# A change to a kernel

A Trainium2 kernel in raw Bass. Each change is traced through the code before it is run; then its result is given, and at the end why.

## The inputs

From the reference program:

~~~python
D_MODEL = 1024
BATCH = 1
SEQ = 256
DEPTH = 1
CHUNK = 64
Q_BLOCK = 128
EPS = 1e-6
FOX_HEADS = 4
FOX_DIM = 128
GDN_HEADS = 4
GDN_DK = 128
GDN_DV = 128
GDN_CONV = 4
SB_HEADS = 4
SB_DIM = 128
MEM_TOKENS = 256
MEM_HEADS = 4
MEM_DIM = 128
D_FF = 2816
FFN_CONV = 3
N_BRANCH = 3
FOX_W = FOX_HEADS * FOX_DIM
GDN_KW = GDN_HEADS * GDN_DK
GDN_VW = GDN_HEADS * GDN_DV
SB_W = SB_HEADS * SB_DIM
MEM_W = MEM_HEADS * MEM_DIM
IN_SPLITS = (
    FOX_W, FOX_W, FOX_W, FOX_HEADS,
    GDN_KW, GDN_KW, GDN_VW, GDN_HEADS, GDN_HEADS, GDN_VW,
    SB_W, SB_W, SB_W,
    N_BRANCH * D_MODEL,
)
N_IN = sum(IN_SPLITS)
D_MIX = D_MODEL
N_ATTN_HEADS = 8
ATTN_HEAD_DIM = 64
D_ATTN = N_ATTN_HEADS * ATTN_HEAD_DIM
D_POOL = D_MIX - D_ATTN
POOL_WINDOWS = (2, 4, 8, 16)
N_POOL_GROUPS = len(POOL_WINDOWS)
POOL_GROUP_DIM = D_POOL // N_POOL_GROUPS
D_IN = 3 * D_ATTN + D_POOL
MOBA_BLOCK = 256
MOBA_TOPK = 3
Q_CHUNK = 32
N_MEM = 256
XA_HEADS = 4
XA_HEAD_DIM = D_MODEL // XA_HEADS
def setup_inputs(seed=0):
    out = dict(first_inputs(seed))
    for name, value in second_inputs(seed + 1).items():
        if name != "x":
            out[name + "_2"] = value
    return out
def setup_inputs(seed=0):
    import zlib
    import numpy as np
    out = dict(_drawn_inputs(seed))
    spreads = {}
    factors = {'norm_mix': 3.277,
     'fox_qnorm': 8.0,
     'fox_knorm': 8.0,
     'gdn_onorm': 6.936,
     'gate_bias': 8.0,
     'norm_xq': 8.0,
     'norm_mem': 8.0,
     'mq_norm': 8.0,
     'mk_norm': 8.0,
     'norm_ffn': 12.602,
     'ffn_conv_b': 24.774,
     'ffn1_pre_g_2': 64.0,
     'ffn1_post_g_2': 64.0,
     'mix_pre_g_2': 48.081,
     'pool_scale_2': 56.432,
     'mix_post_g_2': 54.945,
     'xa_pre_g_2': 8.0,
     'mem_g_2': 6.633,
     'xa_post_g_2': 63.22,
     'ffn2_pre_g_2': 64.0,
     'ffn2_post_g_2': 64.0}
    for name, (base, spread) in spreads.items():
        noise = np.random.default_rng([zlib.crc32(name.encode()), seed]).standard_normal(out[name].shape)
        drawn = base * np.exp(spread * noise) if base else spread * noise
        out[name] = __import__('jax').numpy.asarray(drawn.astype(out[name].dtype))
    for name, factor in factors.items():
        out[name] = (out[name] * factor).astype(out[name].dtype)
    return out
~~~

## The kernel

This version passes the check below. Parts that the changes do not touch are left out, as marked.

~~~python
from contextlib import ExitStack
import numpy as np
import concourse.bass as bass
from concourse import mybir
F32 = mybir.dt.float32
F32R = mybir.dt.float32r
ALU = mybir.AluOpType
ACT = mybir.ActivationFunctionType
AX_X = mybir.AxisListType.X
P = 128
T = 256
NT = T // P
D = 1024
KD = D // P
HD = 128
NH = 4
DFF = 2816
KF = DFF // P
EPS = 1e-6
NEG = -1e30
CH = 64
RING = 3
LEAD = 2
BRANCHES = (2, 0, 1)
FQ, FK, FV, FF = 0, 512, 1024, 1536
GQ = 1540
GB = GQ + 3 * 512
GA = GB + 4
GZ = GA + 4
SQ = GZ + 512
SK, SV = SQ + 512, SQ + 1024
GATES = SQ + 3 * 512
def param_columns():
    col, n = {}, 0
    for name, rows in [("norm_mix", 8), ("norm_xq", 8), ("norm_mem", 8), ("norm_ffn", 8), ("ffn1_pre_g_2", 8),
                       ("mix_pre_g_2", 8), ("xa_pre_g_2", 8), ("mem_g_2", 8), ("ffn2_pre_g_2", 8),
# ... lines 37 to 46 left out
class Plan:
    def __init__(self):
        self.steps, self.number, self.engine = [], {}, {}
        self.count = {"pe": 0, "act": 0, "dve": 0, "pool": 0}
        self.norm_base, self.chunks, self.bank_read, self.bank_wait, self.ready, self.fresh = {}, [], {}, {}, {}, {}
    def add(self, engine, name, *args):
        self.count[engine] += 1
        self.steps.append((engine, name, args))
        self.number[(name, *args)] = self.count[engine]
        self.engine[name] = engine
    def take(self, user, banks, reader):
        self.bank_wait[user] = [r for r in dict.fromkeys(self.bank_read.get(b) for b in banks) if r]
        for b in banks:
            self.bank_read[b] = reader
def build_chunks(w):
# ... lines 62 to 70 left out
    def wide(name, c0, x, evac, banks=None, **k):
        out.append(dict(kind="W", srcs=[((0, 256), kpn(w[name][:, c0:c0 + 256]))], x=x, banks=banks or two_banks(), evac=evac, **k))
    def vals(name, c0, x, evac, banks=None, halves=(0, 1), **k):
        banks = banks or two_banks()
# ... lines 75 to 77 left out
    def rows(name, n, x, evac, base, order=None):
        for nth, j in enumerate(order or range(n)):
            out.append(dict(kind="R", j=j, first=nth == 0, last=nth == n - 1,
                            srcs=[((0, 1024), kpn(w[name][256 * j:256 * j + 256, :]))],
                            x=x, banks=tuple(range(base, base + 4)), evac=evac if nth == n - 1 else None, name=name))
# ... lines 83 to 110 left out
    def xa_k(i, banks=None):
        wide("xa_wkv_2", 256 * i, "m2", "add", banks, to="xk", i=i)
    def xa_v(i, banks=None):
# ... lines 114 to 118 left out
    def ffn(f, gate, up, down, c_up, evac, base):
        for i in range(KF // 2):
            left = KF // 2 - 1 - i
            if f == 0:
                b = 2 * (left % 4)
                cols(gate, 256 * i, "x", (b,), None, f=f, i=i, part="gate")
                cols(up, c_up + 256 * i, "x", (b + 1,), "ffn", f=f, i=i, part="up")
            else:
                b = 4 * ((left + f - 1) % 2)
                wide(gate, 256 * i, "x", "gate", (b, b + 1), f=f, i=i, part="gate")
                wide(up, c_up + 256 * i, "x", "ffn", (b + 2, b + 3), f=f, i=i, part="up")
        rows(down, KF // 2, "h%d" % f, evac, base)
# ... lines 131 to 152 left out
def build_plan(chunks):
    pl = Plan()
    pl.chunks = chunks
# ... lines 156 to 175 left out
    def split(c):
        if c < n:
            pl.add("act", "hi", c)
            pl.add("dve", "lo", c)
    def mm(c, early=True, mid=(), keep=False):
# ... lines 181 to 183 left out
        elif ch["x"] in ("x", "m1", "m2"):
            pl.ready[c], pl.fresh[c] = [], ready[ch["x"]]
# ... lines 186 to 196 left out
        if ch["kind"] in "AWOS":
            if "f" in ch:
                reader = ("cd", ch["i"]) if ch["f"] == 0 else ("ua" if ch["part"] == "up" else "ga", ch["f"], ch["i"])
            else:
                reader = end[ev]
            pl.take(("mm", c, 0), ch["banks"], reader)
        elif ch["kind"] == "V" and ch["half"] == 0:
            pl.take(("mm", c, 0), ch["banks"], ("copy", c + 1))
        elif ch["kind"] == "R" and ch["first"]:
# ... lines 206 to 208 left out
            for t in range(NT):
                pl.take(("mm", c, t), ch["banks"][2 * t:2 * t + 2], end[chunks[e]["evac"]][:1] + (e, t))
# ... lines 211 to 261 left out
    def norm_after(c):
        return {"w_out": "norm_xq", "w_mo": "norm_ffn", "w_down": "ffn1_pre_g_2", "ffn1_w_down_2": "mix_pre_g_2",
# ... lines 264 to 275 left out
            pl.add("dve", "nd", name, t)
    def fill_and_turn(c, name, base):
        pl.add("act", "hi", c + LEAD)
        mm(c, early=False, keep=True)
        norm_turn(name, base)
        pl.add("dve", "add", c)
        pl.add("dve", "lo", c + LEAD)
# ... lines 283 to 292 stand in the diff
        for n, job in enumerate(jobs):
            links.append([("pe", "hn_sum", job), ("act", "hn_r", job), ("dve", "hn_mul", job)]
                         + [("act", "hn_sq", after) for after in jobs[n + 1:n + 2]])
        return links
    def gdn(t):
        c = [[("pe", "g_dec", t), ("dve", "g_mask", t), ("act", "g_exp", t)],
             [("pe", "g_kk", t), ("dve", "g_m", t), ("pool", "g_eye", t)],
# ... lines 300 to 351 left out
    if not any(chain is b for chain in side):
# ... lines 353 to 358 left out
    if not any(chain is b for chain in side):
# ... lines 360 to 387 left out
        c += 2
    for q in range(4):
        pl.add("dve", "mix", q)
        pl.add("act", "mixh", q)
        pl.add("dve", "mixl", q)
    ready["x"] = ("mixl",)
    pl.add("pool", "mem_load")
    mm(c)
    mm(c + 1)
    mm(c + 2)
    norm_scale("norm_mem")
    side.append([[lambda: norm_turn("norm_mem", 0, "m1")]])
    mm(c + 3)
    c += 4
    mm(c)
    mm(c + 1)
    c += 2
    norm_turn("norm_xq", 4)
    side.append(hn("mk0", "mk1"))
    pl.add("pool", "mem2_load")
    for _ in range(2):
# ... lines 409 to 427 left out
    fill_and_turn(c, "norm_ffn", 0)
# ... lines 429 to 442 left out
    norm_turn("mix_pre_g_2", 4)
# ... lines 444 to 456 left out
    for g in range(4):
        pl.take(("pl_mm", g), (2 + g % 2,), ("pl_l", g))
# ... lines 459 to 497 left out
def two_blocks_kernel(nc, w, out):
    chunks = build_chunks(w)
    plan = build_plan(chunks)
    COL, n_first, n_cols = param_columns()
    with ExitStack() as fixed:
# ... lines 503 to 508 left out
        xhl = sb("xhl", [P, KD, 2, T], F32R)
        xh, xl = xhl[:, :, 0, :], xhl[:, :, 1, :]
        ident = sb("ident", [P, P])
# ... lines 512 to 566 left out
        m2hl = sb("m2hl", [P, KD, 2, T], F32R, stack=r2p)
        m2h, m2l = m2hl[:, :, 0, :], m2hl[:, :, 1, :]
        xk_ = sb("xk_", [P, KD, T], stack=r2p)
# ... lines 570 to 572 left out
        mhl = sb("mhl", [P, KD, 2, T], F32R, stack=r2)
# ... lines 574 to 591 left out
        qk_ = sb("qk_", [P, KD, T], stack=r5)
        bv_ = sb("bv_", [P, NT, 512], stack=r5)
        y5h = sb("y5h", [P, KD, T], F32R, stack=r5)
        y5l = sb("y5l", [P, KD, T], F32R, stack=r5)
# ... lines 596 to 599 left out
        r5.close()
        r2p.close()
        dist = cmask
        def row_banks(c, t):
            b = chunks[c]["banks"][2 * t]
            return banks[:, b:b + 2, :].rearrange("p a b -> p (a b)")
        def pool_bank(g):
            return bank(2 + g % 2)[:, 0:T]
        def turned(name, k):
            return bank(plan.norm_base[name] + k // 2)[:, (k % 2) * T:(k % 2 + 1) * T]
        banks = fixed.enter_context(nc.psum_tensor("banks", [P, 8, 512], F32))
        def bank(i):
            return banks[:, i, :]
        def sem(name):
            return fixed.enter_context(nc.semaphore(name))
        pe_done, act_done, dve_done, pool_done = (sem(s) for s in ("pe_done", "act_done", "dve_done", "pool_done"))
        DONE = {"pe": pe_done, "act": act_done, "dve": dve_done, "pool": pool_done}
        raw_in = [sem(f"raw_in{i}") for i in range(RING)]
        x_in, par_in, gate_in, mem_in, mem2_in, gains_in, pw_in, out_done = (
            sem(s) for s in ("x_in", "par_in", "gate_in", "mem_in", "mem2_in", "gains_in", "pw_in", "out_done"))
        act_link, dve_link, pool_link = sem("act_link"), sem("dve_link"), sem("pool_link")
        def at(name, *args):
            return plan.number[(name, *args)]
# ... lines 623 to 628 left out
        LAST_ROWS = {"norm_xq": last["w_out"], "norm_ffn": last["w_mo"], "ffn1_pre_g_2": last["w_down"],
                     "mix_pre_g_2": last["ffn1_w_down_2"], "xa_pre_g_2": last["w_out_2"], "ffn2_pre_g_2": last["xa_wo_2"]}
        NORM_BEFORE = {"norm_xq": "norm_mem", "mem_g_2": "norm_xq", "norm_ffn": "mem_g_2", "ffn1_pre_g_2": "norm_ffn"}
        LAST_NORM = {last["ffn1_w_down_2"]: "ffn1_pre_g_2", last["w_out_2"]: "mix_pre_g_2", last["xa_wo_2"]: "xa_pre_g_2",
# ... lines 633 to 638 left out
                       if (ch.get("to") == to or ch["evac"] == to) and (i is None or ch.get("i") == i))
        def pair(f, i):
            cg, cu = (c for c, ch in enumerate(chunks) if ch.get("f") == f and ch.get("i") == i)
            return cg, cu
        def run(e, engine, steps):
            n = 0
# ... lines 645 to 651 stand in the diff
        def gate_row(i):
            return gates[0:4, i, :]
        W2, E2, GBR, EBR = gates[0:4, 0:2, :], gates[0:4, 2:4, :], gate_row(4), gate_row(5)
        SP2, BETA, GLOG, TAIL, ETAIL, EGC, BEGC = gates[0:4, 6:8, :], *(gate_row(i) for i in range(8, 14))
        R12 = gates[0:12, 14, :]
        prow = gates[:, 0:3, 0:P]
# ... lines 658 to 664 left out
        NORM = {"norm_mix": (x, xh, xl), "norm_xq": (x, xh, xl), "norm_ffn": (x, xh, xl), "norm_mem": (memx, mh, ml),
                "ffn1_pre_g_2": (x, xh, xl), "mix_pre_g_2": (x, xh, xl), "xa_pre_g_2": (x, xh, xl),
# ... lines 667 to 669 left out
        def pcolumn(name, i=0):
            return pcol[:, COL[name] + i:COL[name] + i + 1]
        HN = {}
        for i in range(2):
# ... lines 674 to 676 left out
            HN[f"go{i}"] = (gq_[:, s, :], gKb, gVb, 4, pcolumn("gdn_onorm"), 1.0 / HD, 1.0, gz_[:, s, :])
            HN[f"fq{i}"] = (fq_[:, s, :], S1, PT1, 6, gsc, 1.0 / HD, 1.0, None)
            HN[f"fk{i}"] = (fk_[:, s, :], S1, PT1, 6, pcolumn("fox_knorm"), 1.0 / HD, 1.0, None)
            HN[f"mq{i}"] = (mq_[:, s, :], S2[0], PT2[0], 4, pcolumn("mq_norm"), 1.0 / HD, 1.0, None)
            HN[f"mk{i}"] = (mk_[:, s, :], S2[0], PT2[0], 4, pcolumn("mk_norm"), 1.0 / HD, 1.0, None)
# ... lines 682 to 708 left out
        def _(sp):
            sp.dma_start(x[:, :, :], w["x"].rearrange("(t p) d -> p t d", p=P)).then_inc(x_in, 16)
            sp.dma_start(prow, w["params"].rearrange("(j r) c -> r j c", r=P)).then_inc(par_in, 16)
            for c, ch in enumerate(chunks):
# ... lines 713 to 715 left out
                if c >= RING:
                    sp.wait_ge(dve_done, at("lo", c - RING))
                for (a, b), src in ch["srcs"]:
                    dst = raw[c % RING][:, 0:src.shape[1] * width(ch)].rearrange("p (k n) -> p k n", n=width(ch))
                    sp.dma_start(dst[:, :, a:b], src).then_inc(raw_in[c % RING], 16)
# ... lines 721 to 725 left out
        def _(pool):
# ... lines 727 to 731 left out
            def select(outp, inp, pattern, base, cm, fill, op=ALU.is_ge):
                return pool.affine_select(out=outp, in_=inp, pattern=pattern, compare_op=op, fill=fill,
                                          base=base, channel_multiplier=cm)
            def consts():
                link(pool.memset(ident[:, :], 0.0))
                link(select(ident[:, :], ident[:, :], [[-1, P]], 0, 1, 1.0, ALU.not_equal))
                link(pool.memset(ones[:, :], 1.0))
                pool.memset(eps, EPS).then_inc(pool_done, 1)
            def consts2():
# ... lines 741 to 760 left out
                small_block = ident[:, :]
                for l in range(6):
# ... lines 763 to 766 left out
                    ins = pool.tensor_tensor(lev[:, l, :], big, small_block, ALU.subtract)
# ... lines 768 to 771 left out
            def heads_apart():
                pool.wait_ge(dve_done, at("rows3"))
                for first, row in ((32, cf), (64, gc)):
                    ins = pool.tensor_tensor(picks[first:first + 4, :, :], sel, row.unsqueeze(1).to_broadcast([4, NH, T]), ALU.mult)
                ins.then_inc(pool_done, 1)
            def g_eye(t):
# ... lines 778 to 780 left out
                eye = ident[:, :].unsqueeze(1).to_broadcast([P, NH, P])
                pool.tensor_copy(gX[:, :, :], eye)
                pool.tensor_copy(gY[:, :, :], eye).then_inc(pool_done, 1)
            def l_mask(t, l):
# ... lines 785 to 791 left out
                pool.tensor_tensor(gMs[l % 2][:, :, :], gM[:, :, :], lev[:, l, :].unsqueeze(1).to_broadcast([P, NH, P]),
                                   ALU.mult).then_inc(pool_done, 1)
            def mem_load():
                pool.wait_ge(dve_done, at("mixl", 3))
                pool.dma_start(memx[:, :, :], w["mem"].rearrange("(t p) d -> p t d", p=P)).then_inc(mem_in, 16)
                pool.memset(small[:, 60:61], 0.0).then_inc(pool_done, 1)
            def gain_load(i):
# ... lines 799 to 805 stand in the diff
            def mem2_load():
                pool.wait_ge(dve_done, at("nd", "norm_mem", 1))
# ... lines 808 to 814 stand in the diff
                on_diagonal = dist[:, :].rearrange("p (a b) -> p a b", a=3)[:, 0:3:2, :]
                link(select(on_diagonal, on_diagonal, [[0, 2], [-1, P]], 0, 1, -NEG))
                link(pool.iota(rcnt[:, :, 0:16], [[0, 4], [1, 16]], 1, 0, allow_small_or_imprecise_dtypes=True))
                for g in range(4):
                    pool.memset(rcnt[:, g, 16:T], 1.0 / (2 << g))
                    ins = pool.tensor_scalar(rcnt[:, g, 0:16], rcnt[:, g, 0:16], float(2 << g), None, ALU.min)
# ... lines 821 to 823 left out
        def _(pe):
            def params():
                pe.wait_ge(par_in, 16)
                pe.wait_ge(pool_done, at("consts"))
                for j in range(3):
                    ins = pe.transpose(bank(3)[:, j * P:(j + 1) * P], prow[:, j, :], ident[:, :])
                ins.then_inc(pe_done, 1)
            def mm(c, part):
                ch = chunks[c]
                slot, (Xh, Xl), b = c % RING, XHL[ch["x"]], ch["banks"]
                if part == 0:
                    pe.wait_ge(dve_done, at("lo", c))
                    for step in plan.ready[c]:
                        pe.wait_ge(DONE[plan.engine[step[0]]], at(*step))
                for t in (part, 1) if ch["kind"] == "R" and part == 0 else (part,):
                    for step in plan.bank_wait.get(("mm", c, t), []):
                        pe.wait_ge(DONE[plan.engine[step[0]]], at(*step))
                n = width(ch)
                wh, wl = (t[slot][:, :].rearrange("p (k n) -> p k n", n=n) for t in (whi, wlo))
                if ch["kind"] in "SA":
                    if ch["kind"] == "S":
                        cols_, o = slice(0, P), bank(b[0])[:, 0:T]
                        ks = range(4 * part, 4 * part + 4)
                    else:
# ... lines 848 to 863 stand in the diff
                        for m in range(2):
                            ins = pe.matmul(bank(b[m])[:, 0:T], wl[:, k, m * P:(m + 1) * P], Xh[:, k, :], start=False,
                                            stop=(k == KD - 1), skip_group_check=True)
                elif ch["kind"] == "O":
                    for m in range(2):
                        o = (2 * part + m) * P
                        for k in range(NH):
                            for i, (a, v) in enumerate(((wh, Xh), (wh, Xl), (wl, Xh))):
                                ins = pe.matmul(bank(b[part])[:, m * T:(m + 1) * T], a[:, k, o:o + P], v[:, k, :],
                                                start=(k == 0 and i == 0), stop=(k == NH - 1 and i == 2))
# ... lines 874 to 881 stand in the diff
                                                start=(k == 0 and i == 0), stop=(k == KD - 1 and i == 2))
                else:
                    if ch["name"] == "w_out" and part == 0:
                        pe.wait_ge(dve_done, at("mixl", ch["j"]))
                    for half in range(2):
                        t, q = (part, half) if ch["last"] else (half, part)
# ... lines 888 to 892 left out
                                                    a[:, kk, nb * 512:(nb + 1) * 512],
                                                    start=(ch["first"] and kk == 0 and i == 0),
                                                    stop=(ch["last"] and kk == 1 and i == 2))
                ins.then_inc(pe_done, 1)
            def nt(name, j):
                src = xs1 if name == "norm_mix" else xs
                pe.wait_ge(dve_done, at("nd", name, 1))
                for step in plan.bank_wait[("nt", name, j)]:
                    pe.wait_ge(DONE[plan.engine[step[0]]], at(*step))
                for k in range(2):
                    for t in range(NT):
                        kt = 2 * j + k
                        ins = pe.transpose(bank(plan.norm_base[name] + j)[:, k * T + t * P:k * T + (t + 1) * P],
                                           src[:, t, kt * P:(kt + 1) * P], ident[:, :])
                ins.then_inc(pe_done, 1)
            def rows0p():
                pe.wait_ge(dve_done, at("rows0"))
                for i in range(3):
                    ins = pe.matmul(bank(4 + i // 2)[0:4, (i % 2) * T:(i % 2 + 1) * T], ident[0:12, 4 * i:4 * i + 4], R12,
                                    start=True, stop=True)
                ins.then_inc(pe_done, 1)
            def rows6():
                pe.wait_ge(dve_done, at("rows5"))
                pe.wait_ge(dve_done, at("params_c"))
                for t in range(NT):
                    for j, row in enumerate((BETA, BEGC, ETAIL)):
                        o = (t * 3 + j) * 4
                        ins = pe.transpose(bank(4)[:, o:o + 4], row[:, t * P:(t + 1) * P], ident[0:4, 0:4])
                ins.then_inc(pe_done, 1)
            def hn_sum(job):
                dst, sq, rr, b, *_ = HN[job]
                pe.wait_ge(act_done, at("hn_sq", job))
# ... lines 925 to 931 stand in the diff
                    pe.wait_ge(dve_done, at("hn_mul", HN_BEFORE[job]))
                pe.matmul(bank(b), ones[:, :], flat(sq[:]), start=True, stop=True).then_inc(pe_done, 1)
            def g_dec(t):
                pe.wait_ge(dve_done, at("hn_mul", "gk1"))
                pe.wait_ge(pool_done, at("consts2"))
                if t:
# ... lines 938 to 950 left out
            def g_turn(t):
                pe.wait_ge(dve_done, at("g_m", t))
                s = slice(t * P, (t + 1) * P)
                for b, src in ((4, gk_), (5, gv_)):
                    for h in range(NH):
                        ins = pe.transpose(bank(b)[:, h * P:(h + 1) * P], src[:, h, s], ident[:, :])
                ins.then_inc(pe_done, 1)
            def l_u(t, l):
# ... lines 959 to 964 left out
                for h in range(NH):
                    o = bank(4)[:, h * P:(h + 1) * P]
                    if l == 0:
                        ins = pe.transpose(o, gMs[0][:, h, :], ident[:, :])
# ... lines 969 to 1046 left out
            def pt(kind, h):
# ... lines 1048 to 1052 left out
                for kb in range(2):
                    for t in range(NT):
                        if kind in ("fox", "moba"):
                            if kb <= t:
                                o = slice((kb + t) * P, (kb + t + 1) * P)
                                ins = pe.transpose(bank(b)[:, o], s_[:, o], ident[:, :])
                            continue
                        ins = pe.transpose(bank(b)[:, kb * T + t * P:kb * T + (t + 1) * P],
                                           s_[:, t * T + kb * P:t * T + (kb + 1) * P], ident[:, :])
# ... lines 1062 to 1099 left out
            def pl_mm(g):
# ... lines 1101 to 1103 left out
                for step in plan.bank_wait[("pl_mm", g)]:
                    pe.wait_ge(DONE[plan.engine[step[0]]], at(*step))
# ... lines 1106 to 1108 left out
        def _(act):
# ... lines 1110 to 1115 left out
            def tables(phase):
                ins = nc.scalar.preload_act_table_set(LOG_EXP)
                act.activation(small[:, 59:60], eps, ACT.Copy).then_inc(act_done, 1)
            def hi(c):
# ... lines 1120 to 1122 left out
                act.activation(whi[c % RING][:, :], raw[c % RING][:, :], ACT.Copy).then_inc(act_done, 1)
            def ns(name, t):
                src, junk = NORM[name][0], (xs1 if name == "norm_mix" else xs)
                if name == "norm_mix":
                    act.wait_ge(x_in, 16)
                elif name == "norm_mem":
                    act.wait_ge(mem_in, 16)
                elif name == "mem_g_2":
                    act.wait_ge(mem2_in, 16)
                if name in ("norm_xq", "norm_ffn", "ffn1_pre_g_2"):
                    act.wait_ge(dve_done, at("resid", LAST_ROWS[name], t))
                elif name in LAST_ROWS:
                    act.wait_ge(dve_done, at("post2", LAST_ROWS[name], t))
                if name in NORM_BEFORE:
                    act.wait_ge(pe_done, at("nt", NORM_BEFORE[name], 3))
                act.activation(junk[:, t, :], src[:, t, :], ACT.Square, accum_out=ms[:, t:t + 1]).then_inc(act_done, 1)
            def nr(name, t):
# ... lines 1140 to 1154 stand in the diff
                act.activation(EBR, GBR, ACT.Exp, scale=-1.0)
                link(act.activation(E2, W2, ACT.Abs))
                link(act.activation(E2, E2, ACT.Exp, scale=-1.0))
                act.activation(E2, E2, ACT.Ln, bias=1.0).then_inc(act_done, 1)
            def rows4():
                act.wait_ge(dve_done, at("rows3"))
                act.activation(EGC, gc[:, :], ACT.Exp)
                act.activation(ETAIL, TAIL, ACT.Exp).then_inc(act_done, 1)
            def cv_mul(c):
# ... lines 1164 to 1166 left out
                for m in range(2):
                    ins = act.activation(dst[:, 2 * (i % 2) + m, :], bank(chunks[c]["banks"][0])[:, m * T:(m + 1) * T], ACT.Copy,
                                         scale=pcolumn("gdn_conv", 3 * 12 + 2 * i + m))
# ... lines 1170 to 1175 left out
            def copy(c):
                ch = chunks[c]
                act.wait_ge(pe_done, at("mm", c, 1))
                for t in range(NT):
                    ins = act.activation(TO[ch["to"]][:, t, :], bank(ch["banks"][t]), ACT.Copy)
                ins.then_inc(act_done, 1)
            def gzs():
# ... lines 1183 to 1185 left out
                act.activation(small[:, 59:60], eps, ACT.Copy).then_inc(act_done, 1)
            def gsig(br):
                g = gates[:, 8 * br:8 * br + 8, :]
                act.wait_ge(dve_done, at("add", chunk_of("gate", 11)))
                for f in range(8):
                    ins = act.activation(g[:, f, :], g[:, f, :], ACT.Sigmoid, bias=pcolumn("gate_bias", 8 * br + f))
# ... lines 1192 to 1197 left out
            def hn_r(job):
# ... lines 1199 to 1202 left out
                link(act.activation(flat(rr[:]), bank(b), ACT.Ln, bias=eps, scale=inv))
                act.activation(flat(rr[:]), flat(rr[:]), ACT.Exp, scale=-0.5).then_inc(act_done, 1)
# ... lines 1205 to 1208 left out
            def g_kb(t):
                act.wait_ge(pe_done, at("g_turn", t))
                act.wait_ge(dve_done, at("rows7"))
                for h in range(NH):
                    act.activation(gKb[:, h, :], bank(4)[:, h * P:(h + 1) * P], ACT.Copy, scale=gcols[:, t, 1, h:h + 1])
                    ins = act.activation(gKt[:, h, :], bank(4)[:, h * P:(h + 1) * P], ACT.Copy, scale=gcols[:, t, 2, h:h + 1])
                ins.then_inc(act_done, 1)
            def l_uc(t, l):
                act.wait_ge(pe_done, at("l_u", t, l))
                act.activation(gU[:, :, :], per_head(bank(4)), ACT.Copy).then_inc(act_done, 1)
            def g_w(t):
                act.wait_ge(pe_done, at("g_uw", t))
                act.activation(gU[:, :, :], per_head(bank(5)), ACT.Copy).then_inc(act_done, 1)
# ... lines 1222 to 1224 left out
            def r_oc(t, j):
                act.wait_ge(pe_done, at("r_o", t, j))
                s = slice(t * P + j * CH, t * P + (j + 1) * CH)
                act.activation(gq_[:, :, s], bank(5)[:, 0:NH * CH].rearrange("p (h e) -> p h e", h=NH), ACT.Copy).then_inc(act_done, 1)
            def ex(kind, h):
# ... lines 1230 to 1234 left out
                src = s_ if kind in ("fox", "moba") else bank(b)
                for t in range(NT):
                    ins = act.activation(s_[:, span(kind, t)], src[:, span(kind, t)], ACT.Exp, bias=nm[:, t:t + 1],
                                         scale=f, accum_out=rs[:, t:t + 1])
                ins.then_inc(act_done, 1)
            def pc(kind, h):
# ... lines 1241 to 1245 left out
                act.activation(pt_[:, 0:n], bank(b)[:, 0:n], ACT.Copy).then_inc(act_done, 1)
            def oc(kind, h):
                s_, pt_, b, *_ = lane(kind, h)
                act.wait_ge(pe_done, at("pv", kind, h))
                if kind == "fox":
                    ins = act.activation(fq_[:, h, :], bank(b)[:, 0:T], ACT.Copy)
                elif kind == "mem":
                    ins = act.activation(y2h[:, h, :], bank(b)[:, 0:T], ACT.Copy)
                elif kind == "moba":
                    r = slice(64 * (h % 2), 64 * (h % 2) + 64)
                    ins = act.activation(y5h[r, h // 2, :], bank(b)[r, 0:T], ACT.Copy)
                else:
                    ins = act.activation(y5h[:, 2 * h:2 * h + 2, :], bank(b).rearrange("p (a b) -> p a b", a=2), ACT.Copy)
                ins.then_inc(act_done, 1)
            def z_e(h):
# ... lines 1261 to 1267 left out
                act.activation(S1[:, 0:n], bank(6)[:, 0:n], ACT.Copy, scale=f)
                link(act.activation(PT1[:, 0:n], bank(6)[:, 0:n], ACT.Abs, scale=f))
                link(act.activation(PT1[:, 0:n], PT1[:, 0:n], ACT.Exp, scale=-1.0))
# ... lines 1271 to 1274 left out
            def z_oc(h):
                act.wait_ge(pe_done, at("z_o", h))
                act.activation(sq_[:, h, :], bank(6)[:, 0:T], ACT.Copy).then_inc(act_done, 1)
            def yh(br):
# ... lines 1279 to 1282 left out
                act.activation(ybh[br][:, :, :], (fq_, gq_, sq_)[br][:, :, :], ACT.Copy).then_inc(act_done, 1)
            def mixh(q):
                act.wait_ge(dve_done, at("mix", q))
                act.activation(xh[:, 2 * q:2 * q + 2, :], gates[:, 2 * q:2 * q + 2, :], ACT.Copy).then_inc(act_done, 1)
            def ca(i):
# ... lines 1288 to 1291 left out
                for a, c in enumerate((cg, cu)):
                    for m in range(2):
                        f = a * KF + 2 * i + m
                        ins = act.activation(CA[i % 2][:, a, m * T:(m + 1) * T], bank(chunks[c]["banks"][0])[:, m * T:(m + 1) * T],
                                             ACT.Identity, scale=pcolumn("ffn_conv", 2 * 2 * KF + f), bias=pcolumn("ffn_conv_b", f))
# ... lines 1297 to 1304 left out
                else:
                    act.wait_ge(dve_done, at("ga", f, i))
                    ins = act.activation(SG[i % 2][:, :], CA[i % 2][:, 0, :], ACT.Silu)
                ins.then_inc(act_done, 1)
            def fh(f, i):
                act.wait_ge(dve_done, at("fm", f, i))
                act.activation(hh[:, 2 * i:2 * i + 2, :], mat(SG[i % 2]), ACT.Copy).then_inc(act_done, 1)
            def post1(c, t):
                act.wait_ge(pe_done, at("mm", c, t))
                act.wait_ge(pe_done, at("nt", LAST_NORM[c], 3))
                act.activation(xs[:, t, :], row_banks(c, t), ACT.Square, accum_out=ms[:, t:t + 1]).then_inc(act_done, 1)
            def post_r(c, t):
                link(act.activation(rn[:, t:t + 1], ms[:, t:t + 1], ACT.Ln, bias=eps, scale=1.0 / D))
                act.activation(rn[:, t:t + 1], rn[:, t:t + 1], ACT.Exp, scale=-0.5).then_inc(act_done, 1)
            def pl_h(g):
                act.wait_ge(pe_done, at("pl_mm", g))
                act.activation(y5h[:, 4 + g, :], pool_bank(g), ACT.Copy, scale=pcolumn("pool_scale_2", g)).then_inc(act_done, 1)
            run(act, "act", locals())
        @block.vector
        def _(dve):
# ... lines 1325 to 1329 left out
            def lo(c):
                dve.wait_ge(act_done, at("hi", c))
                dve.tensor_tensor(wlo[c % RING][:, :], raw[c % RING][:, :], whi[c % RING][:, :], ALU.subtract).then_inc(dve_done, 1)
            def params_c():
                dve.wait_ge(pe_done, at("params"))
                link(dve.tensor_copy(pcol[:, :], bank(3)[:, 0:3 * P]))
                dve.tensor_scalar(gsc, pcolumn("fox_qnorm"), float(HD) ** -0.5, None, ALU.mult).then_inc(dve_done, 1)
            def nd(name, t):
# ... lines 1338 to 1350 stand in the diff
            def rows1():
                dve.wait_ge(pe_done, at("rows0p"))
                dve.wait_ge(gate_in, 16)
                dve.tensor_copy(GBR, bank(4)[0:4, 0:T])
                dve.tensor_scalar(W2[:, 1, :], bank(4)[0:4, T:2 * T], dtb, None, ALU.add)
                dve.tensor_scalar(W2[:, 0, :], bank(5)[0:4, 0:T], fbias, -1.0, ALU.add, ALU.mult).then_inc(dve_done, 1)
            def rows3():
# ... lines 1358 to 1362 left out
                dve.tensor_scalar(SP2[:, 0, :], SP2[:, 0, :], -1.0, None, ALU.mult)
                link(dve.tensor_scalar(GLOG, SP2[:, 1, :], ealog, -1.0, ALU.mult, ALU.mult))
                one = ones[0:4, 0:1]
                dve.tensor_tensor_scan(cf[:, :], one.to_broadcast([4, T]), SP2[:, 0, :], 0.0, ALU.mult, ALU.add)
                for j in range(T // CH):
                    s = slice(j * CH, (j + 1) * CH)
                    ins = dve.tensor_tensor_scan(gc[:, s], one.to_broadcast([4, CH]), GLOG[:, s], 0.0, ALU.mult, ALU.add)
                link(ins)
                gcv = gc[:, :].rearrange("h (j c) -> h j c", c=CH)
                dve.tensor_tensor(TAIL.rearrange("h (j c) -> h j c", c=CH), gcv[:, :, CH - 1:CH].to_broadcast([4, T // CH, CH]), gcv,
                                  ALU.subtract).then_inc(dve_done, 1)
            def rows5():
                dve.wait_ge(act_done, at("rows4"))
                dve.tensor_tensor(BEGC, BETA, EGC, ALU.mult).then_inc(dve_done, 1)
# ... lines 1377 to 1380 left out
            def cv_add(c):
# ... lines 1382 to 1384 left out
                for s in (1, 2, 3):
                    for m in range(2):
                        d = dst[:, 2 * (i % 2) + m, s:T]
                        ins = dve.scalar_tensor_tensor(d, bank(chunks[c]["banks"][0])[:, m * T:(m + 1) * T - s],
                                                       pcolumn("gdn_conv", (3 - s) * 12 + 2 * i + m), d, ALU.mult, ALU.add)
# ... lines 1390 to 1392 left out
            def hn_mul(job):
                dst, sq, rr, b, g, inv, f, gate = HN[job]
                dve.wait_ge(act_done, at("hn_r", job))
                ins = dve.scalar_tensor_tensor(dst, dst, g if g is not None else f, mat(rr), ALU.mult, ALU.mult)
                if gate is not None:
                    dve.wait_ge(act_done, at("gzs"))
                    link(ins)
                    ins = dve.tensor_tensor(dst, dst, gate, ALU.mult)
                ins.then_inc(dve_done, 1)
            def g_mask(t):
# ... lines 1403 to 1405 left out
                dve.scalar_tensor_tensor(gAT[:, :, :], dec, -1.0, gdat[:, :].unsqueeze(1).to_broadcast([P, NH, P]),
                                         ALU.mult, ALU.add).then_inc(dve_done, 1)
            def g_m(t):
# ... lines 1409 to 1411 left out
                dve.tensor_tensor(gAT[:, :, :], per_head(bank(5)), gAT[:, :, :], ALU.mult)
                link(dve.tensor_tensor(gM[:, :, :], per_head(bank(4)), gM[:, :, :], ALU.mult))
                for h in range(NH):
                    ins = dve.scalar_tensor_tensor(gM[:, h, :], gM[:, h, :], gcols[:, t, 0, h:h + 1], strict[:, :], ALU.mult, ALU.mult)
                ins.then_inc(dve_done, 1)
            def g_vb(t):
                dve.wait_ge(pe_done, at("g_turn", t))
                for h in range(NH):
                    ins = dve.tensor_scalar(gVb[:, h, :], bank(5)[:, h * P:(h + 1) * P], gcols[:, t, 0, h:h + 1], None, ALU.mult)
                ins.then_inc(dve_done, 1)
            def l_upd(t, l):
                dve.wait_ge(pool_done, at("l_mask", t, l))
                if l == 0:
                    dve.wait_ge(pe_done, at("l_u", t, 0))
                    dve.tensor_tensor(gX[:, :, :], gX[:, :, :], gMs[0][:, :, :], ALU.subtract)
                else:
                    dve.wait_ge(pe_done, at("l_x", t, l))
                    if l < 5:
                        dve.tensor_tensor(gX[:, :, :], gX[:, :, :], per_head(bank(5)), ALU.subtract)
                dve.tensor_tensor(gY[:, :, :], gY[:, :, :], per_head(bank(4)), ALU.subtract).then_inc(dve_done, 1)
# ... lines 1432 to 1435 left out
            def g_qg(t):
                dve.wait_ge(act_done, at("g_egc", t))
                s = slice(t * P, (t + 1) * P)
                dve.tensor_tensor(gq_[:, :, s], gq_[:, :, s], gX[:, :, :], ALU.mult).then_inc(dve_done, 1)
            def r_vn(t, j):
                r = slice(j * CH, (j + 1) * CH)
                dve.wait_ge(pe_done, at("r_ws", t, j))
                dve.tensor_tensor(gMs0[r, :, :], gM[r, :, :], per_head(banks[r, 4, :]), ALU.subtract).then_inc(dve_done, 1)
            def r_s(t, j):
                dve.wait_ge(pe_done, at("r_o", t, j))
                last = (j + 1) * CH - 1
                for h in range(NH):
                    ins = dve.scalar_tensor_tensor(gS[:, h, :], gS[:, h, :], gX[:, h, last:last + 1], bank(4)[:, h * P:(h + 1) * P],
                                                   ALU.mult, ALU.add)
                ins.then_inc(dve_done, 1)
            def sm(kind, h):
# ... lines 1452 to 1458 left out
                elif kind == "moba":
                    dve.wait_ge(pool_done, at("pool_tables"))
                    link(dve.scalar_tensor_tensor(s_[:, 0:n], dist[:, :], -SLOPE[h] / FACTOR[kind], bank(b)[:, 0:n], ALU.mult, ALU.add))
# ... lines 1462 to 1466 left out
                if FACTOR[kind] != 1.0:
                    link(ins)
                    ins = dve.tensor_scalar(nm, nm, FACTOR[kind], None, ALU.mult)
                ins.then_inc(dve_done, 1)
            def pn(kind, h):
# ... lines 1472 to 1474 left out
                for t in range(NT):
                    ins = dve.tensor_scalar(s_[:, span(kind, t)], s_[:, span(kind, t)], rc[:, t:t + 1], None, ALU.mult)
                ins.then_inc(dve_done, 1)
            def ol(kind, h):
# ... lines 1479 to 1487 left out
                dve.tensor_tensor(o, i, hi_, ALU.subtract).then_inc(dve_done, 1)
            def z_lk(h):
# ... lines 1490 to 1494 left out
                link(dve.tensor_scalar(PT1[:, 0:n], PT1[:, 0:n], -1.0, None, ALU.mult))
                for o in (0, T):
                    ins = dve.tensor_tensor(PT1[:, o:o + P], PT1[:, o:o + P], sbm[:, :], ALU.mult)
# ... lines 1498 to 1505 left out
            def yl_(br):
                dve.wait_ge(act_done, at("yh", br))
                dve.tensor_tensor(ybl[br][:, :, :], (fq_, gq_, sq_)[br][:, :, :], ybh[br][:, :, :], ALU.subtract).then_inc(dve_done, 1)
            def gated(c):
# ... lines 1510 to 1512 left out
                for q in range(2):
                    g = gates[:, 8 * ch["br"] + 4 * ch["i"] + 2 * q:8 * ch["br"] + 4 * ch["i"] + 2 * q + 2, :]
                    ins = dve.tensor_tensor(g, g, bank(ch["banks"][q]).rearrange("p (a b) -> p a b", a=2), ALU.mult)
# ... lines 1516 to 1522 left out
            def mixl(q):
                dve.wait_ge(act_done, at("mixh", q))
                dve.tensor_tensor(xl[:, 2 * q:2 * q + 2, :], gates[:, 2 * q:2 * q + 2, :], xh[:, 2 * q:2 * q + 2, :],
                                  ALU.subtract).then_inc(dve_done, 1)
            def resid(c, t):
                dve.wait_ge(pe_done, at("mm", c, t))
                dve.tensor_tensor(x[:, t, :], x[:, t, :], row_banks(c, t), ALU.add).then_inc(dve_done, 1)
            def post0(c, t):
                dve.wait_ge(act_done, at("post1", c, t))
                dve.wait_ge(pe_done, at("nt", LAST_NORM[c], 3))
                dve.wait_ge(gains_in, 16 * (POSTS.index(c) + 1))
                f = 0.5 if chunks[c]["name"] in ("ffn1_w_down_2", "ffn2_w_down_2") else 1.0
                dve.scalar_tensor_tensor(xs[:, t, :], row_banks(c, t), f, gain[:, :], ALU.mult, ALU.mult).then_inc(dve_done, 1)
            def post2(c, t):
                dve.wait_ge(act_done, at("post_r", c, t))
                dve.scalar_tensor_tensor(x[:, t, :], xs[:, t, :], rn[:, t:t + 1], x[:, t, :], ALU.mult, ALU.add).then_inc(dve_done, 1)
            def cd(i):
                dve.wait_ge(act_done, at("ca", i))
                for s in (1, 2):
                    for a, c in enumerate(pair(0, i)):
                        for m in range(2):
                            d = CA[i % 2][:, a, m * T + s:(m + 1) * T]
                            ins = dve.scalar_tensor_tensor(d, bank(chunks[c]["banks"][0])[:, m * T:(m + 1) * T - s],
                                                           pcolumn("ffn_conv", (2 - s) * 2 * KF + a * KF + 2 * i + m), d,
                                                           ALU.mult, ALU.add)
# ... lines 1548 to 1553 left out
            def add(c):
                ch = chunks[c]
                dve.wait_ge(pe_done, at("mm", c, 1))
                i = 2 * ch["i"]
                if ch["to"] == "gate" and i == 0:
                    dve.wait_ge(pool_done, at("consts2"))
                dve.tensor_reduce(TO[ch["to"]][:, i:i + 2, :], halves(c), AX_X, ALU.add).then_inc(dve_done, 1)
# ... lines 1561 to 1570 left out
            def fm(f, i):
                dve.wait_ge(act_done, at("fs", f, i))
                dve.tensor_tensor(SG[i % 2][:, :], SG[i % 2][:, :], CA[i % 2][:, 1, :], ALU.mult).then_inc(dve_done, 1)
            def fl(f, i):
                dve.wait_ge(act_done, at("fh", f, i))
                dve.tensor_tensor(hl[:, 2 * i:2 * i + 2, :], mat(SG[i % 2]), hh[:, 2 * i:2 * i + 2, :], ALU.subtract).then_inc(dve_done, 1)
            def pl_win(g):
# ... lines 1578 to 1586 left out
                link(dve.tensor_tensor(cur, cur, rcnt[:, g, :], ALU.mult))
                dve.tensor_tensor(pin[:, g, :], cur, pin[:, g, :], ALU.subtract).then_inc(dve_done, 1)
            def pl_l(g):
                dve.wait_ge(act_done, at("pl_h", g))
                dve.scalar_tensor_tensor(y5l[:, 4 + g, :], pool_bank(g), pcolumn("pool_scale_2", g), y5h[:, 4 + g, :],
                                         ALU.mult, ALU.subtract).then_inc(dve_done, 1)
# ... lines 1593 to 1616 left out
~~~

## The check

Each version is built for the chip and then run in the instruction-level simulator with its race detector on. The run must end, and the outputs must be finite and agree with the reference within bounds. A version can fail by a data race, a semaphore race, a deadlock, NaN or inf, wrong values, a read of memory that it has not written, or a refusal by the build. The simulator fills memory that was never written with NaN and refuses most reads of bytes that still belong to an earlier tile.

## Change 1, to the kernel above

~~~diff
--- before.py
+++ after.py
@@ -283,10 +283,11 @@
     def norm_turn(name, base, into="x"):
         pl.norm_base[name] = base
         for j in range(4):
-            pl.take(("nt", name, j), (base + j,), ("nl", name, j))
+            pl.take(("nt", name, j), (base + j,), ("nl", name, 2 * j + 1))
             pl.add("pe", "nt", name, j)
-            pl.add("act", "nh", name, j)
-            pl.add("dve", "nl", name, j)
+            for k in (2 * j, 2 * j + 1):
+                pl.add("act", "nh", name, k)
+                pl.add("dve", "nl", name, k)
         ready[into] = ("nl", name)
     def hn(*jobs):
         links = [[("act", "hn_sq", jobs[0])]]
@@ -645,7 +646,7 @@
             for eng, name, args in plan.steps:
                 if eng != engine:
                     continue
-                if n and engine != "pe" and name not in ("hi", "lo"):
+                if n and engine != "pe" and name not in ("hi", "lo", "nh", "nl"):
                     e.wait_ge(DONE[engine], n)
                 steps[name](*args)
                 n += 1
@@ -799,7 +800,7 @@
                 if i:
                     pool.wait_ge(dve_done, at("post2", POSTS[i - 1], 1))
                 else:
-                    pool.wait_ge(dve_done, at("nl", "norm_ffn", 3))
+                    pool.wait_ge(dve_done, at("nl", "norm_ffn", KD - 1))
                 name = ("ffn1_post_g_2", "mix_post_g_2", "xa_post_g_2", "ffn2_post_g_2")[i]
                 pool.dma_start(gain[:, :], w[name].to_broadcast([P, D])).then_inc(gains_in, 16)
                 pool.memset(small[:, 61:62], 0.0).then_inc(pool_done, 1)
@@ -808,7 +809,7 @@
                 pool.dma_start(memx[:, :, :], w["mem_2"].rearrange("(t p) d -> p t d", p=P)).then_inc(mem2_in, 16)
                 pool.memset(small[:, 62:63], 0.0).then_inc(pool_done, 1)
             def pool_tables():
-                pool.wait_ge(dve_done, at("nl", "mix_pre_g_2", 3))
+                pool.wait_ge(dve_done, at("nl", "mix_pre_g_2", KD - 1))
                 pool.dma_start(poolw[:, :, :], w["pool_w_2"].rearrange("(g c) d -> c g d", c=P)).then_inc(pw_in, 16)
                 pool.iota(dist[:, 0:P], [[-1, P]], 0, 1, allow_small_or_imprecise_dtypes=True)
                 link(pool.iota(dist[:, P:P + T], [[-1, T]], P, 1, allow_small_or_imprecise_dtypes=True))
@@ -848,16 +849,16 @@
                         cols_, o = slice(part * P, (part + 1) * P), bank(b[0])[:, part * T:(part + 1) * T]
                         ks = range(KD)
                     for k in ks:
-                        if k % 2 == 0 and part == 0 and c in plan.fresh and plan.fresh[c]:
-                            pe.wait_ge(dve_done, at(*plan.fresh[c], k // 2))
+                        if part == 0 and c in plan.fresh and plan.fresh[c]:
+                            pe.wait_ge(dve_done, at(*plan.fresh[c], k))
                         for i, (a, v) in enumerate(((wh, Xh), (wh, Xl), (wl, Xh))):
                             ins = pe.matmul(o, a[:, k, cols_], v[:, k, :],
                                             start=(k == 0 and i == 0), stop=(k == KD - 1 and i == 2))
                 elif ch["kind"] == "W":
                     both = BOTH[ch["x"]]
                     for k in range(4 * part, 4 * part + 4):
-                        if k % 2 == 0 and c in plan.fresh and plan.fresh[c]:
-                            pe.wait_ge(dve_done, at(*plan.fresh[c], k // 2))
+                        if c in plan.fresh and plan.fresh[c]:
+                            pe.wait_ge(dve_done, at(*plan.fresh[c], k))
                         for m in range(2):
                             pe.matmul(bank(b[m]), wh[:, k, m * P:(m + 1) * P], both[:, k, :, :].rearrange("p a t -> p (a t)"),
                                       start=(k == 0), stop=(k == KD - 1), skip_group_check=True)
@@ -874,8 +875,8 @@
                 elif ch["kind"] == "V":
                     for kk in range(2 * part, 2 * part + 2):
                         k = 4 * ch["half"] + kk
-                        if k % 2 == 0 and c in plan.fresh and plan.fresh[c]:
-                            pe.wait_ge(dve_done, at(*plan.fresh[c], k // 2))
+                        if c in plan.fresh and plan.fresh[c]:
+                            pe.wait_ge(dve_done, at(*plan.fresh[c], k))
                         for t in range(NT):
                             for i, (v, a) in enumerate(((Xh, wh), (Xh, wl), (Xl, wh))):
                                 ins = pe.matmul(bank(b[t]), v[:, k, t * P:(t + 1) * P], a[:, kk, :],
@@ -925,7 +926,7 @@
                 if job == "gq0":
                     pe.wait_ge(dve_done, at("rows7"))
                 if job == "mk0":
-                    pe.wait_ge(dve_done, at("nl", "norm_xq", 3))
+                    pe.wait_ge(dve_done, at("nl", "norm_xq", KD - 1))
                 if job == "go0":
                     pe.wait_ge(dve_done, at("r_s", 1, 1))
                 elif job in HN_BEFORE:
@@ -1140,15 +1141,10 @@
                 act.wait_ge(pool_done, at("consts"))
                 link(act.activation(rn[:, t:t + 1], ms[:, t:t + 1], ACT.Ln, bias=eps, scale=1.0 / D))
                 act.activation(rn[:, t:t + 1], rn[:, t:t + 1], ACT.Exp, scale=-0.5).then_inc(act_done, 1)
-            def nh(name, j):
-                act.wait_ge(pe_done, at("nt", name, j))
+            def nh(name, k):
+                act.wait_ge(pe_done, at("nt", name, k // 2))
                 act.wait_ge(dve_done, at("params_c"))
-                gname = name
-                for k in range(2):
-                    kt = 2 * j + k
-                    ins = act.activation(NORM[name][1][:, kt, :], turned(name, kt), ACT.Copy,
-                                         scale=pcolumn(gname, kt))
-                ins.then_inc(act_done, 1)
+                act.activation(NORM[name][1][:, k, :], turned(name, k), ACT.Copy, scale=pcolumn(name, k)).then_inc(act_done, 1)
             def rows2():
                 act.wait_ge(dve_done, at("rows1"))
                 act.activation(ealog, alog, ACT.Exp)
@@ -1338,13 +1334,10 @@
                 dst = xs1 if name == "norm_mix" else xs
                 dve.wait_ge(act_done, at("nr", name, t))
                 dve.tensor_scalar(dst[:, t, :], NORM[name][0][:, t, :], rn[:, t:t + 1], None, ALU.mult).then_inc(dve_done, 1)
-            def nl(name, j):
-                dve.wait_ge(act_done, at("nh", name, j))
+            def nl(name, k):
+                dve.wait_ge(act_done, at("nh", name, k))
                 _, h_, l_ = NORM[name]
-                for k in range(2):
-                    kt = 2 * j + k
-                    ins = dve.scalar_tensor_tensor(l_[:, kt, :], turned(name, kt), pcolumn(name, kt), h_[:, kt, :], ALU.mult, ALU.subtract)
-                ins.then_inc(dve_done, 1)
+                dve.scalar_tensor_tensor(l_[:, k, :], turned(name, k), pcolumn(name, k), h_[:, k, :], ALU.mult, ALU.subtract).then_inc(dve_done, 1)
             def rows0():
                 dve.wait_ge(pe_done, at("mm", chunk_of("rows", None), 1))
                 dve.tensor_copy(R12, bank(chunks[chunk_of("rows", None)]["banks"][0])[0:12, 0:T]).then_inc(dve_done, 1)
~~~

### Trace

1. The hunks in order.
- `norm_turn`: the bank reader becomes `("nl", name, 2*j+1)`. `nh` and `nl` are added per k, eight each instead of four. Touches the `act_done` and `dve_done` numbering and banks `base..base+3`.
- `run`: `nh` and `nl` lose the same-engine wait `e.wait_ge(DONE[engine], n)`.
- `gain_load`, `pool_tables` and `hn_sum("mk0")`: they wait on `nl` index `KD - 1` = 7 instead of 3.
- `mm`, kinds S/A, W, V: they wait at every k on `at(*plan.fresh[c], k)` instead of `k // 2` at even k.
- `nh(name, k)`: one activation, reads `turned(name, k)`, writes `NORM[name][1][:, k, :]`.
- `nl(name, k)`: one DVE op, reads `turned(name, k)` and `h_[:, k, :]`, writes `l_[:, k, :]`.

2. Does every key in `plan.fresh` have indices 0 to 7? `at` is `plan.number[(name, *args)]`, a plain dictionary lookup. `fresh[c]` is set by `pl.ready[c], pl.fresh[c] = [], ready[ch["x"]]` for x in `("x", "m1", "m2")`. `ready["x"]` has two printed writers:
- `norm_turn` sets `("nl", name)`, which now has k = 0..7.
- `build_plan` sets `ready["x"] = ("mixl",)`, and `mixl` is added by `for q in range(4)`, so only keys `("mixl", 0)` to `("mixl", 3)` exist. The diff leaves this unchanged.

3. Which chunks can carry `fresh = ("mixl",)`? After the assignment come `mm(c)` to `mm(c + 3)`, then `c += 4`, `mm(c)`, `mm(c + 1)`, then `norm_turn("norm_xq", 4)`, which resets `ready["x"]`.
- The first four match `w_out` as four R chunks of 256 rows. The R branch has its own wait, `pe.wait_ge(dve_done, at("mixl", ch["j"]))` with j in 0..3, and its printed lines never read `plan.fresh`.
- The next two follow `norm_turn("norm_mem", 0, "m1")` and precede `hn("mk0", "mk1")`. That places them on the memory input, whose `ready` entry is `("nl", "norm_mem")`.

The chunk list that fixes their x and kind is left out. The printed lines show no S, A, W or V chunk reading `("mixl", 4)`, so no lookup failure is established. The explicit wait in the R branch suggests `mixl` serves only `w_out`.

4. Are the matmul waits right? In kind W, part 0 runs k = 0..3 and part 1 runs k = 4..7. Each waits for `nl(name, k)`, which itself waited for `nh(name, k)`, so both `Xh[:, k]` and `Xl[:, k]` are written. Kind V with half 1, part 1 gives k = 6, 7, in range. The S/A branch keeps `part == 0`. For S with part 1, k = 4..7 had no fresh wait before and has none now; any cover lies in left-out lines. Increments of `dve_done` sit on the single DVE instruction. These waits close.

5. The last-index waits. `at("nl", name, 7)` is the final `nl`. The pool and `mk0` waits therefore sit at the same point as the old index 3. Any left-out use of index 3 cannot be checked.

6. PSUM banks under the finer split. `turned(name, k)` is `bank(norm_base + k // 2)[:, (k % 2) * T:(k % 2 + 1) * T]`. With T = 256, k = 2j takes columns 0:256 and k = 2j+1 takes columns 256:512 of the same bank, on all 128 partitions. For `norm_xq`, base 4:
- k = 0, 1 use bank 4.
- k = 2, 3 use bank 5.
- k = 6, 7 use bank 7.

7. The old order on bank 4. `nh(j=0)` read both halves and incremented on the last. `nl(0)` waited for that and then read both halves. ScalarE moved on to bank 5 while VectorE read bank 4. The two engines never shared a bank.

8. The new order on bank 4, trip by trip.
- ACT `nh(0)` waits for `nt(0)` and `params_c`, reads bank 4 columns 0:256, and raises `act_done` to a = `at("nh", name, 0)`.
- DVE `nl(0)` waits `act_done >= a`, then reads bank 4 columns 0:256.
- ACT `nh(1)` waits only for `at("nt", name, 0)` and `params_c`, both already met. It reads bank 4 columns 256:512.

Does anything order `nh(1)` with `nl(0)`? `nh` has no wait on `dve_done` beyond `params_c`. `nl(0)` waits for `nh(0)`, not `nh(1)`. Both become ready as `nh(0)` finishes and run together. The same holds for `nh(3)` with `nl(2)` on bank 5 and `nh(7)` with `nl(6)` on bank 7.

9. Is that a fault with two readers on disjoint columns? The Trainium skill, "PSUM — Partial Sum Buffer", states that two engines on one bank and quadrant at once raise a collision error. It includes a ScalarE read against a VectorE read, and holds whether they touch the same bytes or disjoint columns; colliding readers get wrong data. Both reads span all four quadrants. The unordered pair exists on every schedule, first in the `norm_mix` turn near the start, and counts as a PSUM bank conflict.

10. The removed same-engine waits. `nh(0)` comes after `nr` on ACT, with other steps between them in some turns. It still waits on `nt`, which waits on `nd(name, 1)`, which waits on `nr`. `nh` writes `xh[:, k]`, earlier read by matmuls and by DVE `mixl` or a previous `nl`. The matmul readers precede `nt` on PE, and the Trainium skill, "TensorE: Matmul & The Clock Gate", gives matmuls in-order completion. The DVE readers precede `nd`, which keeps its own wait. `nl(k)` writes `xl[:, k]`, disjoint from `nl(k-1)`, and reads nothing that its DVE neighbour writes. One difference appears in `fill_and_turn`: `add` comes after the turn and keeps its wait. No new hazard is found here.

11. Bank reuse. `take` records `nl(2j+1)` as the reader of bank `base + j`. `nl(2j+1)` waits for `nh(2j+1)`, which follows `nh(2j)` on ACT. `nl(2j)` precedes it on the DVE FIFO queue, now with no semaphore between them. A later matmul into the bank is thus ordered after `nl(2j)` only through queue order. This is a lesser, possible report and comes later than step 8.

12. Deadlock and legality. Every wait that the change touches points to a step added earlier in plan order, and no cycle is seen. Operands keep their engines and shapes, with one PSUM tensor input per DVE op. No space is added.

13. Weighing. A missing-key refusal at build would come first, but step 3 finds no printed path to it. The overlap of ACT `nh(2j+1)` and DVE `nl(2j)` on one PSUM bank is unordered in every norm turn, from the first one on. The forecast is a data race reported as a bank conflict.

Verdict before the run: it fails with a data race (chance of passing: 17 in 100).

### Result

The version failed with a data race.

~~~text
PsumBankConflict: PSUM bank conflict (core 0): DVE READ(banks) and the earlier Activation READ(banks) both use PSUM bank 4, partitions 0-31, and nothing orders them: the earlier instruction is Activation instruction #9 and engine DVE is only synchronized with Activation instructions through #8.
Prior Instruction I-7807 : ACT Activation wait:S[dve_done]>=1 out=[dt.float32r@xhl_set+512:[[4096, 128], [1, 256]]] in=[dt.float32@banks_set+2304:[[4096, 128], [1, 256]], 0, dt.float32@pcol_set+1:[[384, 128], [1, 1]], 0] func=ActivationFunctionType.Copy  update:S[act_done]++1
Current Instruction I-9715 : DVE TensorScalarPtr wait:S[act_done]>=6 out=[dt.float32r@xhl_set+256:[[4096, 128], [1, 256]]] in=[dt.float32@banks_set+2048:[[4096, 128], [1, 256]], dt.float32@pcol_set:[[384, 128], [1, 1]], dt.float32r@xhl_set:[[4096, 128], [1, 256]]] op0=AluOpType.mult reverse0=False op1=AluOpType.subtract reverse1=False apply_transpose=False is_tensor_scalar_addr=False is_scalar_tensor_tensor=True is_tensor_tensor_scan=False negate_second_output=False  update:S[dve_done]++1
~~~

## Trying a fix

Step 8 found it: in bank 4, `nh(1)`, ScalarE's read at `banks_set+2304`, is unordered with `nl(0)`, VectorE's read at `banks_set+2048` after `act_done>=6`. VectorE must wait for both `nh` reads of the bank; this keeps ScalarE free of new waits and retains per-`k` releases.

~~~diff
--- before.py
+++ after.py
@@ -1336,5 +1336,5 @@
                 dve.tensor_scalar(dst[:, t, :], NORM[name][0][:, t, :], rn[:, t:t + 1], None, ALU.mult).then_inc(dve_done, 1)
             def nl(name, k):
-                dve.wait_ge(act_done, at("nh", name, k))
+                dve.wait_ge(act_done, at("nh", name, k | 1))
                 _, h_, l_ = NORM[name]
                 dve.scalar_tensor_tensor(l_[:, k, :], turned(name, k), pcolumn(name, k), h_[:, k, :], ALU.mult, ALU.subtract).then_inc(dve_done, 1)
~~~

Both `nl` steps of a bank now start after `nh(2j+1)`, the last ScalarE read there, while ScalarE's next `nh` uses another bank. The even `nl` waits for a step added later in the plan, but that `nh` needs only `nt` and `params_c`, so no cycle forms. No count or space changes. The remaining risks are the removed same-engine waits and left-out lines using the old `nl` indices, which the first report may have hidden. Chance of passing: 86 in 100.

The patched version passed the check.

The run confirms that waiting for `nh` at `k | 1` ends the conflict, and that the dropped same-engine waits pass the check; the patched version was not run on a chip. The patch cures the fault. It gives up the overlap of `nl(2j)` with `nh(2j+1)`, so the split of `nh` no longer releases `nl` sooner. A wait in odd `nh` for `nl(k - 1)` is another place to mend.

## Why change 1 failed

The rule comes from the Trainium skill, "PSUM — Partial Sum Buffer": two engines must not use one bank and quadrant at once, even two readers on disjoint columns. On a chip, reads that coincide raise a collision error and mostly return wrong data (not run).

Before the change one `nh` step read both halves of the bank before `nl` began. The same-engine wait dropped in `run` would not order this pair.

The trace in hindsight. Step 11 is false in part: it says that a later matmul is ordered after `nl(2j)` only through queue order. Each `nl` step raises `dve_done` by one, so a wait for the number of `nl(2j+1)` counts the increment of `nl(2j)` too; the original `nl` incremented only on the second of its two instructions.

Step 8 decided it, and step 9 supplied the rule and placed it first in `norm_mix`. The banks were worked for `norm_xq`; the message shows `norm_mix` also at base 4.

Step 3 rested on the left-out chunk list, and steps 4, 5 and 10 partly on left-out lines. The build went through, so the missing `("mixl", 4)` doubt is closed.

Step 12 describes the failing version: in the patched version `nl(2j)` waits for `nh(2j+1)`, which is added after it. No cycle forms, because that `nh` does not wait for an `nl` of its own turn.

The report that step 11 held possible did not come: in the patched version `take` still records only `nl(2j+1)`, and the simulator accepted it.

To carry over. When a ScalarE and VectorE evacuation of PSUM is split into steps smaller than a bank, check each VectorE step against every ScalarE step on the same bank and quadrant, and see that something orders the two. Disjoint columns and read-only access do not exempt the pair.
